# Reordering of the per-pair schedule across ScalarE, VectorE and TensorE: near and far HGRN scores, retention scores, value eviction and the ada-gate reduction

A Trainium2 kernel in raw Bass, reviewed for correctness before it was run.

## The reference

~~~python
import jax, jax.numpy as jnp
from jax import lax
import numpy as np
import math
D_MODEL = 1024
BATCH = 1
SEQ = 512
DEPTH = 1
HG_HEADS = 8
HG_DK = 128
HG_DV = D_MODEL // HG_HEADS
HG_CHUNK = 64
RET_HEADS = 8
RET_DV = D_MODEL // RET_HEADS
RET_DK = RET_DV // 2
RET_CHUNK = 128
ROPE_BASE = 10000.0
EPS = 1e-6
HG_Q = HG_HEADS * HG_DK
HG_V = HG_HEADS * HG_DV
RET_Q = RET_HEADS * RET_DK
RET_V = RET_HEADS * RET_DV
SPLITS = [HG_Q, HG_Q, HG_V, HG_V, RET_Q, RET_Q, RET_V, RET_V, D_MODEL, D_MODEL]
D_IN = sum(SPLITS)
def rms_norm(x, g):
    xf = x.astype(jnp.float32)
    y = xf * lax.rsqrt(jnp.mean(xf * xf, axis=-1, keepdims=True) + EPS)
    return (y * g.astype(jnp.float32)).astype(x.dtype)
def head_rms_norm(o, g):
    H, d = o.shape[-2], o.shape[-1]
    y = o * lax.rsqrt(jnp.mean(o * o, axis=-1, keepdims=True) + EPS)
    y = y * g.astype(jnp.float32).reshape(H, d)
    return y.reshape(o.shape[0], o.shape[1], H * d)
def rotary(t, pos):
    dk = t.shape[-1]
    inv_freq = 1.0 / (ROPE_BASE ** jnp.linspace(0.0, 1.0, dk // 2, dtype=jnp.float32))
    ang = pos.astype(jnp.float32)[:, None] * inv_freq[None, :]
    cos = jnp.cos(ang)[None, :, None, :]
    sin = jnp.sin(ang)[None, :, None, :]
    t1, t2 = t[..., : dk // 2], t[..., dk // 2:]
    return jnp.concatenate([t1 * cos - t2 * sin, t1 * sin + t2 * cos], axis=-1)
def hgrn2_chunkwise(q, fpre, v, lb):
    B, L, H, dk = q.shape
    dv = v.shape[-1]
    C = HG_CHUNK
    N = L // C
    q = jax.nn.silu(q)
    lbh = lb.astype(jnp.float32).reshape(H, dk)
    f = lbh + (1.0 - lbh) * jax.nn.sigmoid(fpre)
    k = 1.0 - f
    logf = jnp.log(f)
    def to_chunks(t):
        return t.reshape(B, N, C, H, t.shape[-1]).transpose(1, 0, 3, 2, 4)
    mask = jnp.tril(jnp.ones((C, C), dtype=bool))[:, :, None]
    def step(S, inp):
        qc, kc, lfc, vc = inp
        b = jnp.cumsum(lfc, axis=2)
        inter = jnp.einsum('bhtd,bhde->bhte', qc * jnp.exp(b), S)
        diff = b[:, :, :, None, :] - b[:, :, None, :, :]
        decay = jnp.exp(jnp.where(mask, diff, -jnp.inf))
        A = jnp.einsum('bhtsd,bhsd->bhts', qc[:, :, :, None, :] * decay, kc)
        intra = jnp.einsum('bhts,bhse->bhte', A, vc)
        b_last = b[:, :, -1:, :]
        S_new = jnp.exp(b_last[:, :, 0, :])[..., None] * S + jnp.einsum(
            'bhsd,bhse->bhde', kc * jnp.exp(b_last - b), vc)
        return S_new, inter + intra
    S0 = jnp.zeros((B, H, dk, dv), jnp.float32)
    _, o = lax.scan(step, S0, (to_chunks(q), to_chunks(k), to_chunks(logf), to_chunks(v)))
    return o.transpose(1, 0, 3, 2, 4).reshape(B, L, H, dv)
def retention_chunkwise(q, k, v):
    B, L, H, dk = q.shape
    dv = v.shape[-1]
    C = RET_CHUNK
    N = L // C
    log_gamma = jnp.log(1.0 - jnp.exp2(-5.0 - jnp.arange(H, dtype=jnp.float32)))
    k = k * (dk ** -0.5)
    qc = q.reshape(B, N, C, H, dk).transpose(0, 3, 1, 2, 4)
    kc = k.reshape(B, N, C, H, dk).transpose(0, 3, 1, 2, 4)
    vc = v.reshape(B, N, C, H, dv).transpose(0, 3, 1, 2, 4)
    idx = jnp.arange(C, dtype=jnp.float32)
    rel = idx[:, None] - idx[None, :]
    Dm = jnp.where(rel >= 0, jnp.exp(log_gamma[:, None, None] * jnp.maximum(rel, 0.0)), 0.0)
    scores = jnp.einsum('bhnid,bhnjd->bhnij', qc, kc) * Dm[:, None]
    intra = jnp.einsum('bhnij,bhnje->bhnie', scores, vc)
    zeta = jnp.exp(log_gamma[:, None] * (C - 1.0 - idx))
    chunk_state = jnp.einsum('bhnjd,bhnje->bhnde', kc * zeta[:, None, :, None], vc)
    chunk_decay = jnp.exp(log_gamma * C)[None, :, None, None]
    def step(R, s):
        return chunk_decay * R + s, R
    R0 = jnp.zeros((B, H, dk, dv), jnp.float32)
    _, R_prev = lax.scan(step, R0, chunk_state.transpose(2, 0, 1, 3, 4))
    R_prev = R_prev.transpose(1, 2, 0, 3, 4)
    xi = jnp.exp(log_gamma[:, None] * (idx + 1.0))
    cross = jnp.einsum('bhnid,bhnde->bhnie', qc * xi[:, None, :, None], R_prev)
    return (intra + cross).transpose(0, 2, 3, 1, 4).reshape(B, L, H, dv)
def first_inputs(seed: int = 0) -> dict:
    key = jax.random.key(seed)
    ks = jax.random.split(key, 12)
    f32 = jnp.float32
    x = jax.random.normal(ks[0], (BATCH, SEQ, D_MODEL), f32)
    c = jax.random.normal(ks[1], (BATCH, D_MODEL), f32)
    norm_g = 1.0 + 0.05 * jax.random.normal(ks[2], (DEPTH, D_MODEL), f32)
    w_ada = 0.5 * D_MODEL ** -0.5 * jax.random.normal(ks[3], (DEPTH, D_MODEL, 3 * D_MODEL), f32)
    b_ada = 0.02 * jax.random.normal(ks[4], (DEPTH, 3 * D_MODEL), f32)
    w_in = D_MODEL ** -0.5 * jax.random.normal(ks[5], (DEPTH, D_MODEL, D_IN), f32)
    hg_lb_logits = 0.5 * jax.random.normal(ks[6], (DEPTH + 1, HG_Q), f32)
    hg_norm_g = 1.0 + 0.05 * jax.random.normal(ks[7], (DEPTH, HG_V), f32)
    ret_norm_g = 1.0 + 0.05 * jax.random.normal(ks[8], (DEPTH, RET_V), f32)
    w_out = D_MODEL ** -0.5 * jax.random.normal(ks[9], (DEPTH, D_MODEL, D_MODEL), f32)
    final_g = 1.0 + 0.05 * jax.random.normal(ks[10], (D_MODEL,), f32)
    return {"x": x, "c": c, "norm_g": norm_g, "w_ada": w_ada, "b_ada": b_ada,
            "w_in": w_in, "hg_lb_logits": hg_lb_logits, "hg_norm_g": hg_norm_g,
            "ret_norm_g": ret_norm_g, "w_out": w_out, "final_g": final_g}
def first_block(x, c, norm_g, w_ada, b_ada, w_in, hg_lb_logits, hg_norm_g, ret_norm_g, w_out, final_g):
    B, L, D = x.shape
    pos = jnp.arange(L, dtype=jnp.int32)
    lower_bounds = jnp.cumsum(jax.nn.softmax(hg_lb_logits.astype(jnp.float32), axis=0), axis=0)
    offsets = np.cumsum([0] + SPLITS)[1:-1].tolist()
    for layer in range(DEPTH):
        mod = jax.nn.silu(c) @ w_ada[layer] + b_ada[layer]
        shift, scale, gate = jnp.split(mod[:, None, :], 3, axis=-1)
        h = rms_norm(x, norm_g[layer]) * (1.0 + scale) + shift
        proj = h @ w_in[layer]
        (hq, hf, hi, hz, rq, rk, rv, rz, ga, gb) = jnp.split(proj, offsets, axis=-1)
        f32 = jnp.float32
        oA = hgrn2_chunkwise(hq.astype(f32).reshape(B, L, HG_HEADS, HG_DK),
                             hf.astype(f32).reshape(B, L, HG_HEADS, HG_DK),
                             hi.astype(f32).reshape(B, L, HG_HEADS, HG_DV),
                             lower_bounds[layer])
        uA = head_rms_norm(oA, hg_norm_g[layer]) * jax.nn.silu(hz.astype(f32))
        qB = rotary(rq.astype(f32).reshape(B, L, RET_HEADS, RET_DK), pos)
        kB = rotary(rk.astype(f32).reshape(B, L, RET_HEADS, RET_DK), pos)
        oB = retention_chunkwise(qB, kB, rv.astype(f32).reshape(B, L, RET_HEADS, RET_DV))
        uB = head_rms_norm(oB, ret_norm_g[layer]) * jax.nn.silu(rz.astype(f32))
        m = (jax.nn.sigmoid(ga.astype(f32)) * uA + jax.nn.sigmoid(gb.astype(f32)) * uB).astype(x.dtype)
        x = x + gate * (m @ w_out[layer])
    return rms_norm(x, final_g)
DEPTH_2 = 2
N_A_LAYERS = DEPTH_2 // 2
N_B_LAYERS = DEPTH_2 - N_A_LAYERS
CONV_WIDTH = 31
HEAD_DIM = 64
N_HEADS = D_MODEL // HEAD_DIM
N_KV_HEADS = N_HEADS // 4
GROUP = N_HEADS // N_KV_HEADS
WINDOW = 128
BLOCK = 128
N_BUCKETS = 32
MAX_DISTANCE = 128
D_FF = -(-8 * D_MODEL // (3 * 256)) * 256
NEG_INF = -1e30
def rmsnorm(x, g):
    xf = x.astype(jnp.float32)
    xf = xf * lax.rsqrt(jnp.mean(xf * xf, axis=-1, keepdims=True) + EPS)
    return (xf * g.astype(jnp.float32)).astype(x.dtype)
def layernorm(x, g, b):
    xf = x.astype(jnp.float32)
    mu = jnp.mean(xf, axis=-1, keepdims=True)
    var = jnp.mean(jnp.square(xf - mu), axis=-1, keepdims=True)
    y = (xf - mu) * lax.rsqrt(var + EPS) * g.astype(jnp.float32) + b.astype(jnp.float32)
    return y.astype(x.dtype)
def swiglu_ffn(x, w_up, w_down):
    gate, up = jnp.split(x @ w_up, 2, axis=-1)
    return (jax.nn.silu(gate) * up) @ w_down
def conformer_conv(x, w_pw1, b_pw1, w_dw, b_dw, ln_g, ln_b, w_pw2, b_pw2):
    a = jax.nn.glu(x @ w_pw1 + b_pw1, axis=-1)
    y = lax.conv_general_dilated(
        a, w_dw[:, None, :].astype(a.dtype), window_strides=(1,),
        padding=((CONV_WIDTH - 1, 0),),
        dimension_numbers=('NWC', 'WIO', 'NWC'),
        feature_group_count=D_MODEL) + b_dw
    y = jax.nn.silu(layernorm(y, ln_g, ln_b))
    return y @ w_pw2 + b_pw2
def t5_causal_bucket(dist):
    max_exact = N_BUCKETS // 2
    d = jnp.maximum(dist, 0)
    log_ratio = jnp.log(jnp.maximum(d, 1).astype(jnp.float32) / max_exact) / math.log(MAX_DISTANCE / max_exact)
    large = max_exact + (log_ratio * (N_BUCKETS - max_exact)).astype(jnp.int32)
    large = jnp.minimum(large, N_BUCKETS - 1)
    return jnp.where(d < max_exact, d, large)
def banded_sink_attention(q, k, v, sinks, rel_bias):
    B, S = q.shape[0], q.shape[1]
    nb = S // BLOCK
    qb = q.reshape(B, nb, BLOCK, N_KV_HEADS, GROUP, HEAD_DIM)
    kb = k.reshape(B, nb, BLOCK, N_KV_HEADS, HEAD_DIM)
    vb = v.reshape(B, nb, BLOCK, N_KV_HEADS, HEAD_DIM)
    pad = ((0, 0), (1, 0), (0, 0), (0, 0), (0, 0))
    k_band = jnp.concatenate([jnp.pad(kb, pad)[:, :-1], kb], axis=2)
    v_band = jnp.concatenate([jnp.pad(vb, pad)[:, :-1], vb], axis=2)
    s = jnp.einsum('bnqhgd,bnkhd->bnhgqk', qb, k_band,
                   preferred_element_type=jnp.float32) * (HEAD_DIM ** -0.5)
    qi = jnp.arange(BLOCK, dtype=jnp.int32)
    kj = jnp.arange(2 * BLOCK, dtype=jnp.int32)
    dist = qi[:, None] + BLOCK - kj[None, :]
    in_window = (dist >= 0) & (dist < WINDOW)
    bias = rel_bias.astype(jnp.float32)[t5_causal_bucket(dist)]
    bias = jnp.transpose(bias, (2, 0, 1)).reshape(N_KV_HEADS, GROUP, BLOCK, 2 * BLOCK)
    key_pos = (jnp.arange(nb, dtype=jnp.int32)[:, None] - 1) * BLOCK + kj[None, :]
    mask = in_window[None, :, :] & (key_pos >= 0)[:, None, :]
    s = jnp.where(mask[None, :, None, None], s + bias, NEG_INF)
    sink = sinks.astype(jnp.float32).reshape(N_KV_HEADS, GROUP, 1, 1)
    m = jnp.maximum(jnp.max(s, axis=-1, keepdims=True), sink)
    p = jnp.exp(s - m)
    probs = p / (jnp.sum(p, axis=-1, keepdims=True) + jnp.exp(sink - m))
    o = jnp.einsum('bnhgqk,bnkhd->bnqhgd', probs.astype(v.dtype), v_band)
    return o.reshape(B, S, N_HEADS * HEAD_DIM)
def second_inputs(seed: int = 0) -> dict:
    key = jax.random.key(seed)
    ks = jax.random.split(key, 24)
    f32 = jnp.float32
    D, HD, KVD = D_MODEL, N_HEADS * HEAD_DIM, N_KV_HEADS * HEAD_DIM
    nrm = lambda k, shape, scale: jax.random.normal(k, shape, f32) * scale
    gain = lambda k, shape: 1.0 + 0.05 * jax.random.normal(k, shape, f32)
    return {
        "x": jax.random.normal(ks[0], (BATCH, SEQ, D), f32),
        "norm_mix": gain(ks[1], (DEPTH_2, D)),
        "norm_ffn": gain(ks[2], (DEPTH_2, D)),
        "conv_w_pw1": nrm(ks[3], (N_A_LAYERS, D, 2 * D), D ** -0.5),
        "conv_b_pw1": nrm(ks[4], (N_A_LAYERS, 2 * D), 0.02),
        "conv_w_dw": nrm(ks[5], (N_A_LAYERS, CONV_WIDTH, D), CONV_WIDTH ** -0.5),
        "conv_b_dw": nrm(ks[6], (N_A_LAYERS, D), 0.02),
        "conv_ln_g": gain(ks[7], (N_A_LAYERS, D)),
        "conv_ln_b": nrm(ks[8], (N_A_LAYERS, D), 0.02),
        "conv_w_pw2": nrm(ks[9], (N_A_LAYERS, D, D), D ** -0.5),
        "conv_b_pw2": nrm(ks[10], (N_A_LAYERS, D), 0.02),
        "norm_kv": gain(ks[11], (D,)),
        "w_kv": nrm(ks[12], (D, 2 * KVD), D ** -0.5),
        "w_q": nrm(ks[13], (N_B_LAYERS, D, HD), D ** -0.5),
        "w_o": nrm(ks[14], (N_B_LAYERS, HD, D), HD ** -0.5),
        "sinks": nrm(ks[15], (N_B_LAYERS, N_HEADS), 0.5),
        "rel_bias": nrm(ks[16], (N_BUCKETS, N_HEADS), 0.5),
        "ffn_w_up": nrm(ks[17], (DEPTH_2, D, 2 * D_FF), D ** -0.5),
        "ffn_w_down": nrm(ks[18], (DEPTH_2, D_FF, D), D_FF ** -0.5),
        "norm_final": gain(ks[19], (D,)),
    }
def second_block(x, norm_mix, norm_ffn, conv_w_pw1, conv_b_pw1, conv_w_dw, conv_b_dw,
              conv_ln_g, conv_ln_b, conv_w_pw2, conv_b_pw2, norm_kv, w_kv, w_q, w_o,
              sinks, rel_bias, ffn_w_up, ffn_w_down, norm_final):
    B, S = x.shape[0], x.shape[1]
    h = x
    k_shared = v_shared = None
    for l in range(DEPTH_2):
        if l < N_A_LAYERS:
            i = l
            h = h + conformer_conv(rmsnorm(h, norm_mix[l]), conv_w_pw1[i], conv_b_pw1[i],
                                   conv_w_dw[i], conv_b_dw[i], conv_ln_g[i], conv_ln_b[i],
                                   conv_w_pw2[i], conv_b_pw2[i])
        else:
            if l == N_A_LAYERS:
                kv = rmsnorm(h, norm_kv) @ w_kv
                k_flat, v_flat = jnp.split(kv, 2, axis=-1)
                k_shared = k_flat.reshape(B, S, N_KV_HEADS, HEAD_DIM)
                v_shared = v_flat.reshape(B, S, N_KV_HEADS, HEAD_DIM)
            j = l - N_A_LAYERS
            q = (rmsnorm(h, norm_mix[l]) @ w_q[j]).reshape(B, S, N_HEADS, HEAD_DIM)
            attn = banded_sink_attention(q, k_shared, v_shared, sinks[j], rel_bias)
            h = h + attn @ w_o[j]
        h = h + swiglu_ffn(rmsnorm(h, norm_ffn[l]), ffn_w_up[l], ffn_w_down[l])
    return rmsnorm(h, norm_final)
def setup_inputs(seed=0):
    out = dict(first_inputs(seed))
    for name, value in second_inputs(seed + 1).items():
        if name != "x":
            out[name + "_2"] = value
    return out
def reference(
    x, c, norm_g, w_ada, b_ada, w_in, hg_lb_logits, hg_norm_g, ret_norm_g, w_out, final_g,
    norm_mix_2, norm_ffn_2, conv_w_pw1_2, conv_b_pw1_2, conv_w_dw_2, conv_b_dw_2, conv_ln_g_2,
    conv_ln_b_2, conv_w_pw2_2, conv_b_pw2_2, norm_kv_2, w_kv_2, w_q_2, w_o_2, sinks_2,
    rel_bias_2, ffn_w_up_2, ffn_w_down_2, norm_final_2,
):
    x = first_block(
        x, c, norm_g, w_ada, b_ada, w_in, hg_lb_logits, hg_norm_g, ret_norm_g, w_out, final_g,
    )
    return second_block(
        x, norm_mix_2, norm_ffn_2, conv_w_pw1_2, conv_b_pw1_2, conv_w_dw_2, conv_b_dw_2,
        conv_ln_g_2, conv_ln_b_2, conv_w_pw2_2, conv_b_pw2_2, norm_kv_2, w_kv_2, w_q_2, w_o_2,
        sinks_2, rel_bias_2, ffn_w_up_2, ffn_w_down_2, norm_final_2,
    )
_drawn_inputs = setup_inputs
def setup_inputs(seed=0):
    import zlib
    import numpy as np
    out = dict(_drawn_inputs(seed))
    spreads = {}
    factors = {'norm_g': 3.268,
     'b_ada': 3.12,
     'hg_lb_logits': 7.003,
     'hg_norm_g': 8.0,
     'ret_norm_g': 8.0,
     'conv_b_pw1_2': 3.627,
     'conv_ln_b_2': 3.868,
     'norm_kv_2': 4.274,
     'sinks_2': 8.0}
    for name, (base, spread) in spreads.items():
        noise = np.random.default_rng([zlib.crc32(name.encode()), seed]).standard_normal(out[name].shape)
        drawn = base * np.exp(spread * noise) if base else spread * noise
        out[name] = __import__('jax').numpy.asarray(drawn.astype(out[name].dtype))
    for name, factor in factors.items():
        out[name] = (out[name] * factor).astype(out[name].dtype)
    return out
~~~

## The kernel before

This version passed the check below.

Parts that the change does not touch are left out, as marked.

~~~python
from contextlib import ExitStack
import numpy as np
import concourse.bass as bass
from concourse import mybir
F32 = mybir.dt.float32
F32R = mybir.dt.float32r
I32 = mybir.dt.int32
ACT = mybir.ActivationFunctionType
ALU = mybir.AluOpType
AX_X = mybir.AxisListType.X
P = 128
T = 512
D = 1024
KC = D // P
NT = T // P
SLOTS = 4
EPS = 1e-6
HEADS = 8
PAIRS = HEADS // 2
LEVELS = 7
TINY = 1e-19
RET_DK = 64
ROT_HALF = RET_DK // 2
TAPS = 31
PAD = TAPS - 1
FF_CHUNKS = 22
FF_PARTS = (8, 8, 6)
AH = 16
KVH = 4
HD = 64
BAND = 256
REACH = 383
NEG = -1e30
ADA_CHUNKS = 2 * KC
DVE_CONV = 5
GLU_LOOP = DVE_CONV // 2
PE_CONV = KC - DVE_CONV
TAP_GROUP = 8
TAP_GROUPS = -(-TAPS // TAP_GROUP)
PAIR_CHUNKS = 20
GATE_CHUNKS = (8, 9)
# ... lines 42 to 56 left out
START, QUADS = phase_starts()
VEC = {}
# ... lines 59 to 65 left out
VECS = _at
CONSTS = 16 * 5
LN = "natural_log"
PAIR_STEPS = 39
FIRST_LOW = 2
LAST_LOW = 2
# ... lines 72 to 90 left out
def program(nc, weights, ada_in, c_in, xT, vec_in, sinks_in, rel_in, ret_tab, lvl_in, eye_in, tri_in, hot_in, ident_in,
            rel_scratch, outT):
    ctx = ExitStack()
    with ctx:
        def sb(name, shape, dt=F32, where=ctx):
            return where.enter_context(nc.sbuf_tensor(name, shape, dt))
        def sem(name):
            return ctx.enter_context(nc.semaphore(name))
# ... lines 99 to 186 left out
        gps = ctx.enter_context(nc.psum_tensor("gps", [P, SLOTS, T], F32))
        aps = ctx.enter_context(nc.psum_tensor("aps", [P, 4, T], F32))
# ... lines 189 to 281 left out
        FAR = ((0, 0, 3), (1, 3, 5), (2, 5, 6))
        LEVEL_BANKS = ((0, 1), (2, 3), (4, 5), (6,))
        PREP_SPLIT = 2
        RMS_MIX, RMS_FIRST, RMS_LN, RMS_FF0, RMS_ATTN, RMS_FF1, RMS_LAST = range(7)
        SUMS = {}
        USED = {}
# ... lines 288 to 291 left out
        U_LV = (0, 15)
        U_SC = (7, 22)
        U_AV = ((11, 12), (26, 27))
        U_NORM = ((13, 14), (28, 29))
        USES = (8, 8, 7, 7)
# ... lines 297 to 325 left out
        def _(pool):
            TT = nc.gpsimd.tensor_tensor
# ... lines 328 to 365 left out
            with pool.Fori(0, GLU_LOOP) as i:
                I = i + START["pw1"]
# ... lines 368 to 374 left out
            I = START["pw1"] + GLU_LOOP
# ... lines 376 to 428 left out
        def _(act):
            own = Steps(act, act_own)
            def w_high(I, j):
                act.wait_ge(raw_in[j], I * 16 + 16)
                act.wait_ge(tile_done[j], I + 1)
                nc.scalar.copy(w_hi[:, j, :], w_raw[:, j, :]).then_inc(hi_ready[j], 1)
            def ahead(I, j):
                if not isinstance(I, int) or I * SLOTS + j + 3 < QUADS * SLOTS:
                    w_high(I + (j + 3) // SLOTS, (j + 3) % SLOTS)
# ... lines 438 to 473 left out
            with act.Fori(0, PAIRS) as p:
                def at(c):
                    return p * (PAIR_CHUNKS // SLOTS) + (START["pairs"] + c // SLOTS)
                def chunk(c):
                    ahead(at(c), c % SLOTS)
                    return full(at(c), c % SLOTS)
                def bank(u):
# ... lines 481 to 487 left out
                def far_scores(e):
                    u = U_LV[e] + 5
                    nc.scalar.copy(at_h[:, P:T], bank(u)[:, 0:3 * P]).then_inc(taken[u % 4], 1)
                    b = bank(u + 1)
# ... lines 492 to 501 left out
                        nc.scalar.activation(dst[:], bank(u), ACT.Ln, bias=eps_col[:], scale=1.0 / P)\
                            .then_inc(taken[u % 4], 1)
                    for r, dst in enumerate((lnv, rstd)):
                        u = U_NORM[e][r]
                        act.wait_ge(taken[u % 4], p * USES[u % 4] + (u // 4 + 2))
                        nc.scalar.activation(dst[:], dst[:], ACT.Exp, scale=-0.5).then_inc(hnorm, 1)
                for e in range(2):
                    nc.scalar.activation(forget[:, e, :], chunk(e), ACT.Sigmoid).then_inc(evicted[e], 1)
                act.wait_ge(gates_used, p * 4 + 1)
                for e in range(2):
                    nc.scalar.activation(sq[:, e, :], chunk(2 + e), ACT.Sigmoid).then_inc(q_sig, 1)
                tables()
                act.wait_ge(f_ready, p + 1)
                nc.scalar.activation(forget[:], forget[:], ACT.Ln).then_inc(logf_ready, 1)
                act.wait_ge(mixed_ready, p * 2 + 1)
                act.dma_start(gates[:], ret_tab[bass.ds(p, 1)].rearrange("a p n t -> p (a n) t")).then_inc(tabs_in, 16)
                ahead(at(4), 0)
                decays(0)
                def values(c, r):
                    full(at(c + 1), (c + 1) % SLOTS)
                    act.sem_inc(tile_done[c % SLOTS], 1)
                    for n in range(2):
                        b = gps[:, (c + n) % SLOTS, :]
                        nc.scalar.copy(val[:, 2 * n:2 * n + 2, r, :], b.rearrange("p (t v) -> p t v", t=2))\
                          .then_inc(evicted[(c + n) % SLOTS], 1)
                values(4, 0)
                for n in range(2):
                    b = full(at(6 + n), 2 + n)
                    nc.scalar.copy(rqk[:, n, :], b)
                    for r in range(0, P, ROT_HALF):
                        o = r ^ ROT_HALF
                        last = nc.scalar.copy(unit[o:o + ROT_HALF, n, :], b[r:r + ROT_HALF, :])
                    last.then_inc(evicted[2 + n], 1)
                    ahead(at(7 + n), (7 + n) % SLOTS)
                ahead(at(9), 1)
                far_scores(0)
                ahead(at(10), 2)
                decays(1)
                values(10, 1)
                ahead(at(11), 3)
                def gate_product(c, e, first):
                    b = chunk(c) if c < PAIR_CHUNKS - 1 else full(at(c), c % SLOTS)
                    if first:
                        k = c - 12 if c == 12 or c == 13 else c - 14
                        if c >= 16:
                            act.wait_ge(gates_used, p * 4 + (1 + e + 1))
                        nc.scalar.activation(sq[:, e, :], b, ACT.Sigmoid).then_inc(gate_sig, 1)
                    else:
                        act.wait_ge(evicted[(c - 2) % SLOTS], at(c - 2) + 2)
                        nc.scalar.activation(sq[:, e, :], b, ACT.Sigmoid).then_inc(evicted[c % SLOTS], 1)
                gate_product(12, 0, True)
                gate_product(13, 1, True)
                head_square(0, 0)
                gate_product(14, 0, False)
                head_square(0, 1)
                gate_product(15, 1, False)
                tables()
                head_rstd(0)
                gate_product(16, 0, True)
                far_scores(1)
                gate_product(17, 1, True)
                head_square(1, 0)
                head_square(1, 1)
                gate_product(18, 0, False)
                ahead(at(19), 3)
                tables()
                head_rstd(1)
                nc.scalar.preload_act_table(ACT.Sigmoid)
                gate_product(19, 1, False)
            act.dma_start(res[:], xT.rearrange("(k p) t -> p k t", p=P)).then_inc(res_in, 16)
            for c in range(KC):
                if c in (0, KC - 1):
                    act.wait_ge(mixed_ready, 2 * PAIRS + (0 if c == 0 else 1))
                nc.scalar.copy(xa_hi[:, c, :], mixed[:, c, :]).then_inc(m_hi, 1)
            act.dma_start(hot[:], hot_in).then_inc(hot_in_sem, 16)
# ... lines 577 to 579 left out
            def residual(phase, n, gain=None, dst=None, double=None):
                tables()
                for c in range(KC):
                    ahead(START[phase] + c // SLOTS, c % SLOTS)
                    act.wait_ge(evicted[c % SLOTS], START[phase] + c // SLOTS + 2)
                    if gain is not None:
# ... lines 586 to 603 left out
            def glu_halves(I, n, c):
                ahead(I, 2 * n)
                ahead(I, 2 * n + 1)
                at = bass.ds(c, 1)
                full(I, 2 * n)
# ... lines 609 to 615 left out
            with act.Fori(0, GLU_LOOP) as i:
                I = i + START["pw1"]
# ... lines 618 to 657 left out
            def ffn(layer, hidden, n_next, gain=None, dst=None):
                for part, n in enumerate(FF_PARTS):
                    f0 = layer * FF_CHUNKS + sum(FF_PARTS[:part])
                    with act.Fori(0, n // 2) as i:
                        I = i + START[f"up{layer}{part}"]
                        for m in range(2):
                            ahead(I, 2 * m)
                            act.wait_ge(evicted[2 * m], I + 2)
                            nc.scalar.activation(sq[:, m, :], sq[:, m, :], ACT.Silu).then_inc(silu_ready, 1)
                            ahead(I, 2 * m + 1)
                            act.wait_ge(ff_ready, i * 2 + (f0 + m + 1))
                            nc.scalar.copy(hidden[:, bass.ds(i * 2 + m, 1), :], hbuf[:, 2 * m:2 * m + 1, :]).then_inc(ff_hi, 1)
                    if part < len(FF_PARTS) - 1:
                        with act.Fori(0, KC // SLOTS) as i:
                            for j in range(SLOTS):
                                ahead(i + START[f"down{layer}{part}"], j)
                residual(f"down{layer}{len(FF_PARTS) - 1}", n_next, gain, dst)
            ffn(0, xa_hi, RMS_ATTN, lambda c: vcol("norm_kv", c), xb_hi)
            I = START["kv"]
            ahead(I, 0)
            for c in range(KC):
                gain_high(xa_hi, c, lambda c: vcol("norm_mix", KC + c))
            ahead(I, 1)
            act.wait_ge(sum_done, SUMS[RMS_ATTN])
            own.done(nc.scalar.activation(r_col[:, 0, :], aps[:, 2, 0:NT], ACT.Ln, bias=eps_col[:], scale=1.0 / D))
            own.done(nc.scalar.activation(r_col[:, 1, :], r_col[:, 0, :], ACT.Exp, scale=-0.5))
            rms_finish(RMS_ATTN)
            ahead(I, 2)
            full(I, 3)
            act.sem_inc(tile_done[2], 1)
            ahead(I, 3)
            for t in range(NT):
                ins = nc.scalar.mul(vtok[:, t, :], gps[:, 2 + t // 2, (t % 2) * 2 * P:(t % 2 + 1) * 2 * P], r_col[:, 1, t:t + 1])
# ... lines 691 to 711 left out
            for c in range(KC + 1):
                if c < KC:
                    ahead(START["q"] + c // SLOTS, c % SLOTS)
                if c >= 1:
                    attention_out(c - 1)
# ... lines 717 to 723 left out
        def _(dve):
            own = Steps(dve, dve_own)
            TT, TS, STT = nc.vector.tensor_tensor, nc.vector.tensor_scalar, nc.vector.scalar_tensor_tensor
# ... lines 727 to 796 left out
            with dve.Fori(0, PAIRS) as p:
# ... lines 798 to 800 left out
                def chunk(c):
                    return full(at(c), c % SLOTS)
                def was_evicted(c):
                    dve.wait_ge(evicted[c % SLOTS], at(c) + 2)
                def bank(u):
                    dve.wait_ge(bank_full[u % 4], p * USES[u % 4] + (u // 4 + 1))
                    return aps[:, u % 4, :]
                def was_taken(u):
                    dve.wait_ge(taken[u % 4], p * USES[u % 4] + (u // 4 + 2))
                def exponents(e):
                    x = cum[:, e, :]
                    for level in range(LEVELS):
                        left, right, mid = halves(x, level)
                        to_left, to_right, _ = halves(kt[:, level, :], level)
                        TT(to_left, mid, left, ALU.subtract)
                        TT(to_right, right, mid, ALU.subtract)
                    tiles = x.rearrange("p (t s) -> p t s", s=P)
                    TT(hbuf[:, 0, :].rearrange("p (t s) -> p t s", s=P),
                       tiles[:, :, P - 1:P].to_broadcast([P, NT, P]), tiles, ALU.subtract).then_inc(exps_ready, 1)
                def decayed(e):
                    dve.wait_ge(decay_ready, p * 2 + (e + 1))
                    qe, ke, grow = q[:, e, :], key[:, e, :], hbuf[:, 1, :]
                    def keys(l0, l1):
                        TT(kt[:, l0:l1, :], kt[:, l0:l1, :], ke[:, None, :].to_broadcast([P, l1 - l0, T]), ALU.mult)\
                            .then_inc(prep_done, 1)
                    for level in range(LEVELS):
                        _, right, _ = halves(qe, level)
                        _, dec, _ = halves(kt[:, level, :], level)
                        h = (P >> level) // 2
                        own.mark(TT(qt[:, level, :].rearrange("p (n h) -> p n h", h=h), right, dec, ALU.mult))
                    own.wait()
                    keys(0, PREP_SPLIT)
                    keys(PREP_SPLIT, LEVELS)
                    TT(k_far[:, :, :], ke[:, 0:3 * P].rearrange("p (t s) -> p t s", s=P),
                       hbuf[:, 0, 0:3 * P].rearrange("p (t s) -> p t s", s=P), ALU.mult)
                    TT(q_far[:, 0, :], qe[:, P:2 * P], grow[:, P:2 * P], ALU.mult)
                    TT(q_far[:, 3, :], qe[:, 2 * P:3 * P], grow[:, 2 * P:3 * P], ALU.mult)
                    own.done(TT(q_far[:, 5, :], qe[:, 3 * P:], grow[:, 3 * P:], ALU.mult))
                    TS(q_far[:, 1, :], q_far[:, 3, :], grow[:, 2 * P - 1:2 * P], None, ALU.mult)
                    own.done(TS(q_far[:, 4, :], q_far[:, 5, :], grow[:, 3 * P - 1:3 * P], None, ALU.mult))
                    TS(q_far[:, 2, :], q_far[:, 4, :], grow[:, 2 * P - 1:2 * P], None, ALU.mult).then_inc(prep_done, 1)
                def near_scores(e):
                    u = U_LV[e]
                    for n, levels in enumerate(LEVEL_BANKS):
                        b = bank(u + n)
                        dve.sem_inc(passed, 1)
                        for m, level in enumerate(levels):
                            h = (P >> level) // 2
                            out = diag(at_h).rearrange("p t (n s) -> p t n s", s=2 * h)[:, :, :, h:]
                            mask = lvl_mask[:, level, :].rearrange("p (n h) -> p n h", h=h)[:, None, :, :]
                            data = b[:, m * T // 2:(m + 1) * T // 2].rearrange("p (t n h) -> p t n h", t=NT, h=h)
                            ins = nc.vector.copy_predicated(out, mask.to_broadcast([P, NT, P // 2 // h, h]), data)
                            if m < len(levels) - 1:
                                own.done(ins)
                                dve.sem_inc(passed, 1)
                            else:
                                ins.then_inc(taken[(u + n) % 4], 1)
                                was_taken(u + n)
                    u += len(LEVEL_BANKS)
                    b = bank(u)
                    dve.sem_inc(passed, 1)
                    nc.vector.copy_predicated(diag(at_h), eye_mask[:, None, :].to_broadcast([P, NT, P]),
                                              b.rearrange("p (t s) -> p t s", s=P)).then_inc(taken[u % 4], 1)
                def causal(e):
                    for j in range(NT):
                        u = U_SC[e] + j
                        n = T - j * P
                        TT(at_r[:, j * (T + P):(j + 1) * T], bank(u)[:, 0:n], tri[:, 0:n], ALU.mult).then_inc(taken[u % 4], 1)
                def normalize(e, r, dst):
                    u = U_AV[e][r]
                    dve.wait_ge(hnorm, p * 4 + (2 * e + r + 1))
                    TT(dst, aps[:, u % 4, :], (lnv, rstd)[r][:], ALU.mult).then_inc(taken[u % 4], 1)
                    was_taken(u)
                def z_gate(c, e, r, gain):
                    dve.wait_ge(gate_sig, p * 4 + (2 * r + e + 1))
                    STT(gates[:, 2 * r + e, :], gps[:, c % SLOTS, :], vdyn(gain, p * 2 + e), sq[:, e, :],
                        ALU.mult, ALU.mult).then_inc(evicted[c % SLOTS], 1)
                def branch_gate(c, e, r):
                    was_evicted(c)
                    was_evicted(c - 2)
                    TT(gates[:, 2 * r + e, :], gates[:, 2 * r + e, :], sq[:, e, :], ALU.mult).then_inc(gates_used, 1)
                for e in range(2):
                    was_evicted(e)
                    own.mark(TS(forget[:, e, :], forget[:, e, :], one_minus[:, bass.ds(p * 2 + e, 1)],
                                lower[:, bass.ds(p * 2 + e, 1)], ALU.mult, ALU.add))
                own.wait()
                own.done(TS(key[:], forget[:], -1.0, 1.0, ALU.mult, ALU.add))
                TS(forget[:], forget[:], TINY, None, ALU.max).then_inc(f_ready, 1)
                for e in range(2):
                    dve.wait_ge(q_sig, p * 2 + (e + 1))
                    TT(q[:, e, :], gps[:, 2 + e, :], sq[:, e, :], ALU.mult).then_inc(evicted[2 + e], 1)
                dve.wait_ge(logf_ready, p + 1)
                for e in range(2):
                    own.mark(nc.vector.tensor_tensor_scan(cum[:, e, :], reset[:], forget[:, e, :], 0.0, ALU.mult, ALU.add))
                own.wait()
                exponents(0)
                for e in range(2):
                    was_evicted(2 + e)
                decayed(0)
                for e in range(2):
                    c = GATE_CHUNKS[e]
                    dve.wait_ge(raw_in[c % SLOTS], at(c) * 16 + 16)
                    own.done(nc.vector.tensor_tensor_reduce(
                        hbuf[:, 2:4, :].rearrange("p e t -> p (e t)"), w_raw[:, c % SLOTS, :], silu_c, op0=ALU.mult, op1=ALU.add,
                        scale=1.0, scalar=0.0, accum_out=gate_sum[:, e:e + 1]))
                    dve.sem_inc(hi_ready[c % SLOTS], 1)
                    dve.sem_inc(lo_ready[c % SLOTS], 1)
                    TT(mod[:, bass.ds(p * 2 + (2 * KC + e), 1)], gate_sum[:, e:e + 1], vdyn("b_ada", p * 2 + (2 * KC + e)),
                       ALU.add)
                near_scores(0)
                for e in range(2):
                    was_evicted(4 + e)
                    dve.sem_inc(evicted[e], 1)
                dve.wait_ge(tabs_in, p * 16 + 16)
                for n in range(2):
                    was_evicted(6 + n)
                    own.mark(TT(unit[:, n, :], unit[:, n, :], gates[:, 2 * n + 1, :], ALU.mult))
                    own.done(TT(rqk[:, n, :], rqk[:, n, :], gates[:, 2 * n, :], ALU.mult))
                    TT(rqk[:, n, :], rqk[:, n, :], unit[:, n, :], ALU.add).then_inc(rot_ready, 1)
                dve.wait_ge(rot_ready, p * 2 + 2)
                bank(U_LV[0] + 6)
                exponents(1)
                decayed(1)
                causal(0)
                z_gate(12, 0, 0, "hg_norm_g")
                z_gate(13, 1, 0, "hg_norm_g")
                branch_gate(14, 0, 0)
                branch_gate(15, 1, 0)
                normalize(0, 0, unit[:, 0, :])
                normalize(0, 1, unit[:, 1, :])
                dve.wait_ge(gates_used, p * 4 + 3)
                def take_norm(e, r):
                    own.done(TT(gates[:, 2 * r + e, :], gates[:, 2 * r + e, :], unit[:, r, :], ALU.mult))
                take_norm(0, 0)
                z_gate(16, 0, 1, "ret_norm_g")
                near_scores(1)
                was_evicted(16)
                take_norm(0, 1)
                z_gate(17, 1, 1, "ret_norm_g")
                causal(1)
                branch_gate(18, 0, 1)
                dve.wait_ge(gates_used, p * 4 + 4)
                TT(mixed[:, bass.ds(p * 2, 1), :], gates[:, 0:1, :], gates[:, 2:3, :], ALU.add).then_inc(mixed_ready, 1)
                normalize(1, 0, unit[:, 0, :])
                take_norm(1, 0)
                was_evicted(17)
                normalize(1, 1, unit[:, 1, :])
                take_norm(1, 1)
                branch_gate(19, 1, 1)
                dve.wait_ge(gates_used, p * 4 + 5)
                TT(mixed[:, bass.ds(p * 2 + 1, 1), :], gates[:, 1:2, :], gates[:, 3:4, :], ALU.add).then_inc(mixed_ready, 1)
                own.leave(PAIRS)
            dve.wait_ge(m_lo, FIRST_LOW)
            for c in range(FIRST_LOW, KC):
                dve.wait_ge(m_hi, c + 1)
                dve.wait_ge(mixed_ready, 2 * PAIRS + 1)
                TT(xa_lo[:, c, :], mixed[:, c, :], xa_hi[:, c, :].bitcast(F32), ALU.subtract).then_inc(m_lo, 1)
            nc.vector.memset(rel[32:33, :], NEG).then_inc(rel_copied, 1)
            nc.vector.memset(glu[:, :, 0:PAD], 0.0)
            taps = vec[:, VEC["w_dw"]:VEC["w_dw"] + TAP_GROUPS * TAP_GROUP * KC].rearrange("p (k c) -> p k c", c=KC)
            dve.wait_ge(taps_high, 1)
            TT(tap_lo[:], taps[:, :, DVE_CONV:], tap_hi[:].bitcast(F32), ALU.subtract).then_inc(taps_ready, 1)
            dve.wait_ge(res_in, 16)
            for j in range(2):
                dve.wait_ge(evicted[2 + j], START["w_out"] + 1)
            def residual(phase, n, scale=None, shift=None, build=None, double=False):
                def add_squares(m):
                    dve.wait_ge(sq_ready, KC * n + m + 1)
                    if m > 1:
                        dve.wait_ge(sq_used, USED[n] + m - 1)
                    ins = TT(lnv[:], sq[:, 0, :] if m == 1 else lnv[:], sq[:, m % 2, :], ALU.add)
# ... lines 972 to 1005 left out
            def convolve(chunks):
# ... lines 1007 to 1010 left out
                for k in range(TAPS):
                    for n, c in enumerate(chunks):
                        out, src = conv[:, bass.ds(c, 1), :], glu[:, bass.ds(c, 1), k:k + T]
                        w = vdyn("w_dw", c + k * KC)
                        own.wait(own.local - len(chunks) + 1)
                        if k == 0:
                            own.mark(TS(out, src, w, vdyn("b_dw", c), ALU.mult, ALU.add))
# ... lines 1018 to 1043 left out
            def ffn(layer, hidden_hi, hidden_lo, norm, n_next, build=None):
                dve.wait_ge(rstd_ready, norm + 1)
                for part, n in enumerate(FF_PARTS):
                    f0 = layer * FF_CHUNKS + sum(FF_PARTS[:part])
                    with dve.Fori(0, n // 2) as i:
                        I = i + START[f"up{layer}{part}"]
                        for m in range(2):
# ... lines 1051 to 1058 left out
                            TT(hidden_lo[:, bass.ds(i * 2 + m, 1), :], hbuf[:, 2 * m:2 * m + 1, :],
                               hidden_hi[:, bass.ds(i * 2 + m, 1), :].bitcast(F32), ALU.subtract).then_inc(ff_lo, 1)
                    if part < len(FF_PARTS) - 1:
                        with dve.Fori(0, KC // SLOTS) as i:
                            for j in range(SLOTS):
                                r = res[:, bass.ds(i * SLOTS + j, 1), :]
                                full(i + START[f"down{layer}{part}"], j)
                                TT(r, gps[:, j:j + 1, :], r, ALU.add).then_inc(evicted[j], 1)
                residual(f"down{layer}{len(FF_PARTS) - 1}", n_next, build=build)
            ffn(0, xa_hi, xa_lo, RMS_FF0, RMS_ATTN, (X_KV, lambda c: vcol("norm_kv", c), xb_hi, xb_lo))
            for c in range(KC):
# ... lines 1070 to 1116 left out
        def _(pe):
# ... lines 1118 to 1163 left out
            def sum_running(n, double=False, columns=False):
                pe.wait_ge(sq_used, USED[n] + KC - 2)
                pe.wait_ge(sq_ready, KC * n + KC)
                mm(aps[:, 0, :], ones[:], lnv[:], start=True, stop=False)
                last = mm(aps[:, 0, :], ones[:], sq[:, 1, :], start=False, stop=True)
                if double:
                    mm(aps[:, 1, :], ones[:], hbuf[:, 2, :], start=True, stop=False)
                    last = mm(aps[:, 1, :], ones[:], hbuf[:, 1, :], start=False, stop=True)
                if columns:
                    for t in range(NT):
                        tok = slice(t * P, (t + 1) * P)
                        mm(aps[:, 2, t:t + 1], lnv[:, tok], ones[:, 0:1], start=True, stop=False)
                        last = mm(aps[:, 2, t:t + 1], sq[:, 1, tok], ones[:, 0:1], start=False, stop=True)
                last.then_inc(sum_done, 1)
            def x_wait(b):
                return lambda k: pe.wait_ge(x_ready, KC * b + k + 1)
            xa, xb = (xa_hi, xa_lo), (xb_hi, xb_lo)
            pe.wait_ge(made, 1)
            for c in range(KC):
                sum_squares(RMS_MIX, c)
            for k in range(KC - 3):
                for c in range(3):
                    dense(START["pairs"], c, xa, operand=x_wait(X_MIX) if c == 0 else None, part=(k, k + 1))
            for c in range(3):
                dense(START["pairs"], c, xa, operand=x_wait(X_MIX) if c == 0 else None, part=(KC - 3, KC))
            def pair(p):
                def at(c):
                    return p * (PAIR_CHUNKS // SLOTS) + (START["pairs"] + c // SLOTS)
                def feature(c):
                    dense(at(c), c % SLOTS, xa)
                def bank(u):
                    pe.wait_ge(taken[u % 4], p * USES[u % 4] + (u // 4 + 1))
                    return aps[:, u % 4, :]
                def was_taken(u):
                    pe.wait_ge(taken[u % 4], p * USES[u % 4] + (u // 4 + 2))
                def hgrn_scores(e):
                    u = U_LV[e]
                    for n, levels in enumerate(LEVEL_BANKS):
                        if n < 2:
                            pe.wait_ge(prep_done, p * 6 + (3 * e + n + 1))
                        b = bank(u + n)
                        for m, level in enumerate(levels):
                            for t in range(NT):
                                h = P // 2
                                o = m * T // 2 + t * h
                                last = mm(b[:, o:o + h], kt[:, level, t * P:(t + 1) * P], qt[:, level, t * h:(t + 1) * h],
                                          start=True, stop=True)
                        last.then_inc(bank_full[(u + n) % 4], 1)
                    u += len(LEVEL_BANKS)
                    b = bank(u)
                    for t in range(NT):
                        s = slice(t * P, (t + 1) * P)
                        last = mm(b[:, s], key[:, e, s], q[:, e, s], start=True, stop=True)
                    last.then_inc(bank_full[u % 4], 1)
                    pe.wait_ge(prep_done, p * 6 + (3 * e + 3))
                    b = bank(u + 1)
                    mm(b[:, 0:3 * P], k_far[:, 0, :], q_far[:, 0:3, :].rearrange("p n t -> p (n t)"), start=True, stop=True)\
                        .then_inc(bank_full[(u + 1) % 4], 1)
                    b = bank(u + 2)
                    mm(b[:, 0:2 * P], k_far[:, 1, :], q_far[:, 3:5, :].rearrange("p n t -> p (n t)"), start=True, stop=True)
                    mm(b[:, 2 * P:3 * P], k_far[:, 2, :], q_far[:, 5, :], start=True, stop=True)\
                        .then_inc(bank_full[(u + 2) % 4], 1)
                def ret_scores(e):
                    pe.wait_ge(rot_ready, p * 2 + 2)
                    rows = slice(e * RET_DK, (e + 1) * RET_DK)
                    for j in range(NT):
                        u = U_SC[e] + j
                        mm(bank(u)[:, 0:T - j * P], rqk[rows, 1, j * P:(j + 1) * P], rqk[rows, 0, j * P:],
                           start=True, stop=True).then_inc(bank_full[u % 4], 1)
                def attend(e, r):
                    if r == 0:
                        for u in range(U_LV[e], U_LV[e] + 7):
                            if u >= U_LV[e] + 3:
                                was_taken(u)
                    else:
                        for j in range(NT):
                            was_taken(U_SC[e] + j)
                    u = U_AV[e][r]
                    b, at_x = bank(u), (at_h, at_r)[r]
                    for n in range(2):
                        c = (4, 10)[r] + n
                        pe.wait_ge(evicted[c % SLOTS], at(c) + 2)
                    for j in range(NT):
                        last = mm(b[:, j * P:], val[:, j, r, e * P:(e + 1) * P], at_x[:, j * (T + P):(j + 1) * T],
                                  start=j == 0, stop=j == NT - 1)
                    last.then_inc(bank_full[u % 4], 1)
                def head_sum(e, r):
                    u = U_NORM[e][r]
                    pe.wait_ge(osq_ready, p * 4 + (2 * e + r + 1))
                    mm(bank(u), ones[:], hbuf[:, 2 + r, :], start=True, stop=True).then_inc(bank_full[u % 4], 1)
                if isinstance(p, int):
                    feature(3)
                    pe.wait_ge(consts_in, CONSTS)
                else:
                    for c in range(4):
                        feature(c)
                dense_tokens(at(4), 0, xa)
                feature(6)
                feature(7)
                hgrn_scores(0)
                for c in GATE_CHUNKS:
                    pe.sem_inc(tile_done[c % SLOTS], 1)
                dense_tokens(at(10), 2, xa)
                feature(12)
                feature(13)
                ret_scores(0)
                attend(0, 0)
                feature(14)
                attend(0, 1)
                head_sum(0, 0)
                feature(15)
                head_sum(0, 1)
                feature(16)
                hgrn_scores(1)
                feature(17)
                ret_scores(1)
                attend(1, 0)
                attend(1, 1)
                feature(18)
                head_sum(1, 0)
                head_sum(1, 1)
                feature(19)
            pair(0)
            with pe.Fori(1, PAIRS) as p:
                pair(p)
            def layer(phase, x, blocks=KC, operand=None, first=0):
                for c in range(first, KC):
                    dense(START[phase] + c // SLOTS, c % SLOTS, x, blocks, operand if c == 0 else None)
            def layer_then(phase, quads, x, operand, between):
                I = START[phase]
                for j in range(SLOTS):
                    dense(I, j, x, operand=operand if j == 0 else None)
                    if j == 0:
                        between()
                with pe.Fori(1, quads) as i:
                    for j in range(SLOTS):
                        dense(i + I, j, x)
            dense_behind(START["w_out"], 0, xa, lambda k: pe.wait_ge(m_hi, k + 1), lambda k: pe.wait_ge(m_lo, k + 1))
            layer("w_out", xa, first=1)
            pe.wait_ge(hot_in_sem, 32)
            pe.wait_ge(rel_copied, 1)
            mm(aps[0:AH, 3, 0:REACH + 1], rel[:], hot[:], start=True, stop=True).then_inc(rel_full, 1)
            layer_then("pw1", KC // 2, xb, x_wait(X_CONV_IN), lambda: sum_running(RMS_FIRST, double=True))
            for m in range(PE_CONV):
                pe.wait_ge(glu_low, m + 1)
                if m >= 2:
                    pe.wait_ge(conv_copied, m - 1)
                k0 = first_group(m) * TAP_GROUP
                for k in range(k0, TAPS):
# ... lines 1313 to 1330 left out
            def ffn(layer_n, b, norm, x, hidden):
                for part, n in enumerate(FF_PARTS):
# ... lines 1333 to 1341 left out
                    down = f"down{layer_n}{part}"
                    if part < len(FF_PARTS) - 1:
                        with pe.Fori(0, KC // SLOTS) as i:
                            for j in range(SLOTS):
# ... lines 1346 to 1349 left out
            I = START["kv"]
# ... lines 1351 to 1369 left out
            def band_values(c):
# ... lines 1371 to 1378 left out
                for e in range(2):
                    pe.wait_ge(pt_ready, 2 * c + e + 1)
                    g = 2 * (c // 4) + e
                    for n in range(NT):
                        tiles = [(n, 0)] if n == 0 else [(n - 1, 2 * n - 1), (n, 2 * n)]
                        for m, (kb, x) in enumerate(tiles):
                            last = mm(gps[e * HD:(e + 1) * HD, (c + 3) % SLOTS, n * P:(n + 1) * P], vtok[:, kb, g * HD:(g + 1) * HD],
                                      pT[:, e, x, :], start=m == 0, stop=m == len(tiles) - 1)
                last.then_inc(o_full, 1)
            for c in range(KC):
# ... lines 1389 to 1411 left out
def weight_stream(w_ada, w_in, w_out, pw1, pw2, w_kv, w_q, w_o, up, down):
# ... lines 1413 to 1434 left out
    for layer in range(2):
# ... lines 1436 to 1441 left out
        for n in FF_PARTS:
# ... lines 1443 to 1445 left out
            f += n
    assert len(out) == QUADS * SLOTS
    return np.stack([chunk(w) for w in out])
def ada_chunks(w_ada):
    order = [n for c in range(KC) for n in (KC + c, c)]
    return np.stack([np.ascontiguousarray(w_ada[:, c * P:(c + 1) * P].T) for c in order])
def shape_constants():
# ... lines 1453 to 1455 left out
    cos, sin = (np.tile(f(ang.astype(np.float64)).T, (2, 1)) for f in (np.cos, np.sin))
# ... lines 1457 to 1485 left out
def kernel(**inputs):
# ... lines 1487 to 1509 left out
    aps = {k: nc.dram_tensor(f"{k}_dram", v.shape, mybir.dt.from_np(v.dtype), kind="ExternalInput").ap()
           for k, v in arrays.items()}
    scratch = nc.dram_tensor("rel_scratch_dram", (AH, P, REACH + 1), F32, kind="Internal").ap()
    outT = nc.dram_tensor("outT_dram", (D, T), F32, kind="ExternalOutput").ap()
# ... lines 1514 to 1517 left out
~~~

## The change

The change shortens stalls inside the loop over head pairs. The HGRN score work is split into a level part (`hgrn_levels` / `near_levels`) and a remainder (`hgrn_rest` / `near_eye`), so TensorE can run the retention value projection between them and issue `ret_scores(0)` before `feature(13)`. VectorE does the ada-gate reduction while ScalarE computes the first decays, and it runs `exponents(1)`, `near_eye(0)` and `causal(0)` before `decayed(1)`. ScalarE evicts the retention values before the far scores. The arithmetic is meant to stay the same.

~~~diff
--- before.py
+++ after.py
@@ -533,13 +533,13 @@
                         last = nc.scalar.copy(unit[o:o + ROT_HALF, n, :], b[r:r + ROT_HALF, :])
                     last.then_inc(evicted[2 + n], 1)
                     ahead(at(7 + n), (7 + n) % SLOTS)
                 ahead(at(9), 1)
+                values(10, 1)
                 far_scores(0)
                 ahead(at(10), 2)
+                ahead(at(11), 3)
                 decays(1)
-                values(10, 1)
-                ahead(at(11), 3)
                 def gate_product(c, e, first):
                     b = chunk(c) if c < PAIR_CHUNKS - 1 else full(at(c), c % SLOTS)
                     if first:
                         k = c - 12 if c == 12 or c == 13 else c - 14
@@ -838,9 +838,9 @@
                     own.done(TT(q_far[:, 5, :], qe[:, 3 * P:], grow[:, 3 * P:], ALU.mult))
                     TS(q_far[:, 1, :], q_far[:, 3, :], grow[:, 2 * P - 1:2 * P], None, ALU.mult)
                     own.done(TS(q_far[:, 4, :], q_far[:, 5, :], grow[:, 3 * P - 1:3 * P], None, ALU.mult))
                     TS(q_far[:, 2, :], q_far[:, 4, :], grow[:, 2 * P - 1:2 * P], None, ALU.mult).then_inc(prep_done, 1)
-                def near_scores(e):
+                def near_levels(e):
                     u = U_LV[e]
                     for n, levels in enumerate(LEVEL_BANKS):
                         b = bank(u + n)
                         dve.sem_inc(passed, 1)
@@ -855,9 +855,10 @@
                                 dve.sem_inc(passed, 1)
                             else:
                                 ins.then_inc(taken[(u + n) % 4], 1)
                                 was_taken(u + n)
-                    u += len(LEVEL_BANKS)
+                def near_eye(e):
+                    u = U_LV[e] + len(LEVEL_BANKS)
                     b = bank(u)
                     dve.sem_inc(passed, 1)
                     nc.vector.copy_predicated(diag(at_h), eye_mask[:, None, :].to_broadcast([P, NT, P]),
                                               b.rearrange("p (t s) -> p t s", s=P)).then_inc(taken[u % 4], 1)
@@ -894,11 +895,8 @@
                     own.mark(nc.vector.tensor_tensor_scan(cum[:, e, :], reset[:], forget[:, e, :], 0.0, ALU.mult, ALU.add))
                 own.wait()
                 exponents(0)
                 for e in range(2):
-                    was_evicted(2 + e)
-                decayed(0)
-                for e in range(2):
                     c = GATE_CHUNKS[e]
                     dve.wait_ge(raw_in[c % SLOTS], at(c) * 16 + 16)
                     own.done(nc.vector.tensor_tensor_reduce(
                         hbuf[:, 2:4, :].rearrange("p e t -> p (e t)"), w_raw[:, c % SLOTS, :], silu_c, op0=ALU.mult, op1=ALU.add,
@@ -906,9 +904,12 @@
                     dve.sem_inc(hi_ready[c % SLOTS], 1)
                     dve.sem_inc(lo_ready[c % SLOTS], 1)
                     TT(mod[:, bass.ds(p * 2 + (2 * KC + e), 1)], gate_sum[:, e:e + 1], vdyn("b_ada", p * 2 + (2 * KC + e)),
                        ALU.add)
-                near_scores(0)
+                for e in range(2):
+                    was_evicted(2 + e)
+                decayed(0)
+                near_levels(0)
                 for e in range(2):
                     was_evicted(4 + e)
                     dve.sem_inc(evicted[e], 1)
                 dve.wait_ge(tabs_in, p * 16 + 16)
@@ -917,12 +918,13 @@
                     own.mark(TT(unit[:, n, :], unit[:, n, :], gates[:, 2 * n + 1, :], ALU.mult))
                     own.done(TT(rqk[:, n, :], rqk[:, n, :], gates[:, 2 * n, :], ALU.mult))
                     TT(rqk[:, n, :], rqk[:, n, :], unit[:, n, :], ALU.add).then_inc(rot_ready, 1)
                 dve.wait_ge(rot_ready, p * 2 + 2)
+                exponents(1)
+                near_eye(0)
+                causal(0)
                 bank(U_LV[0] + 6)
-                exponents(1)
                 decayed(1)
-                causal(0)
                 z_gate(12, 0, 0, "hg_norm_g")
                 z_gate(13, 1, 0, "hg_norm_g")
                 branch_gate(14, 0, 0)
                 branch_gate(15, 1, 0)
@@ -932,9 +934,10 @@
                 def take_norm(e, r):
                     own.done(TT(gates[:, 2 * r + e, :], gates[:, 2 * r + e, :], unit[:, r, :], ALU.mult))
                 take_norm(0, 0)
                 z_gate(16, 0, 1, "ret_norm_g")
-                near_scores(1)
+                near_levels(1)
+                near_eye(1)
                 was_evicted(16)
                 take_norm(0, 1)
                 z_gate(17, 1, 1, "ret_norm_g")
                 causal(1)
@@ -1195,9 +1198,9 @@
                     pe.wait_ge(taken[u % 4], p * USES[u % 4] + (u // 4 + 1))
                     return aps[:, u % 4, :]
                 def was_taken(u):
                     pe.wait_ge(taken[u % 4], p * USES[u % 4] + (u // 4 + 2))
-                def hgrn_scores(e):
+                def hgrn_levels(e):
                     u = U_LV[e]
                     for n, levels in enumerate(LEVEL_BANKS):
                         if n < 2:
                             pe.wait_ge(prep_done, p * 6 + (3 * e + n + 1))
@@ -1208,9 +1211,10 @@
                                 o = m * T // 2 + t * h
                                 last = mm(b[:, o:o + h], kt[:, level, t * P:(t + 1) * P], qt[:, level, t * h:(t + 1) * h],
                                           start=True, stop=True)
                         last.then_inc(bank_full[(u + n) % 4], 1)
-                    u += len(LEVEL_BANKS)
+                def hgrn_rest(e):
+                    u = U_LV[e] + len(LEVEL_BANKS)
                     b = bank(u)
                     for t in range(NT):
                         s = slice(t * P, (t + 1) * P)
                         last = mm(b[:, s], key[:, e, s], q[:, e, s], start=True, stop=True)
@@ -1259,23 +1263,25 @@
                         feature(c)
                 dense_tokens(at(4), 0, xa)
                 feature(6)
                 feature(7)
-                hgrn_scores(0)
+                hgrn_levels(0)
                 for c in GATE_CHUNKS:
                     pe.sem_inc(tile_done[c % SLOTS], 1)
                 dense_tokens(at(10), 2, xa)
+                hgrn_rest(0)
                 feature(12)
+                ret_scores(0)
                 feature(13)
-                ret_scores(0)
                 attend(0, 0)
                 feature(14)
                 attend(0, 1)
                 head_sum(0, 0)
                 feature(15)
                 head_sum(0, 1)
                 feature(16)
-                hgrn_scores(1)
+                hgrn_levels(1)
+                hgrn_rest(1)
                 feature(17)
                 ret_scores(1)
                 attend(1, 0)
                 attend(1, 1)
~~~

## The check

The check is the build for the chip, then a run in the instruction-level simulator with its race detector on. The run must end, and the outputs must be finite and agree with the reference within bounds. The ways it can end:

A. it passes
B. a data race: two accesses to the same memory (SBUF, PSUM or DRAM) that nothing orders, a PSUM bank conflict among them
C. a semaphore race: a wait that different increments can meet, or an increment or clear that is not ordered with a wait and can change what the wait sees
D. deadlock or hang: instructions wait on each other for ever, whether the build finds the cycle, the simulator stops, or the run times out
E. NaN or inf turns up in an output or on the way
F. wrong values: finite, but they differ from the reference by more than the check allows
G. a read of memory that was never written or still holds another tile's data, or an access out of bounds
H. the build refuses the kernel: no space, an operand or instruction that the hardware rules do not allow, or a check of the builder such as low-precision accumulation
I. the chip stops the program with an error

## The review, before the run

Per pair, the `aps` uses of e=0 are u=0..3 (levels), 4 (eye), 5 and 6 (far), 7..10 (retention scores), 11 and 12 (attend), 13 and 14 (head sums). The bank is u%4.

**Reuse of `kt`, `qt`, `k_far`, `q_far` (highest risk).** `bank(U_LV[0] + 6)` used to stand before `exponents(1)` and now stands after it.
- `exponents(1)` writes `kt` and `hbuf[:, 0]`. TensorE reads `kt` only in `hgrn_levels(0)`. `near_levels(0)` has already waited `bank(u + n)` for n=0..3, so every level matmul is complete.
- `hgrn_rest(0)` reads `key`, `q`, `k_far` and `q_far`, none of which `exponents(1)` writes.
- `decayed(1)` overwrites `k_far` and `q_far`. It stays behind `bank(U_LV[0] + 6)`, and `causal(0)` has by then waited for u=10 on the same bank.
- ScalarE's `decays(1)` rewrites `kt` and `hbuf` rows 0 and 1. It follows `exps_ready`, which VectorE raises after `decayed(0)` has read them.

**Deadlock.** The new order, engine by engine:
- TensorE: levels(0), `tile_done` for chunks 8 and 9, `dense_tokens(at(10))`, rest(0), feature 12, `ret_scores(0)`, feature 13, attend.
- ScalarE: w_high(12), `values(10, 1)`, `far_scores(0)`, w_high(13), w_high(14), `decays(1)`, `gate_product(12)`.
- VectorE: reduction, `decayed(0)`, levels(0), rotation, `exponents(1)`, `near_eye(0)`, `causal(0)`, `decayed(1)`.

Each wait points backwards:
- w_high(12) needs TensorE past levels(0) and raw chunk 12, which VectorE's `lo_ready` for chunk 8 releases.
- `values(10, 1)` needs `dense_tokens(10)`, whose hi halves come from `ahead` of 7 and 8.
- rest(0) needs u=0, 1, 2 taken and the third `prep_done`.
- `ret_scores(0)` needs u=3 and 4 from VectorE, u=5 and 6 from ScalarE, and `rot_ready`.
- w_high(14) needs `tile_done[2]` for chunk 10, which ScalarE raises itself in `values(10, 1)`.
- `decays(1)` needs only `exponents(1)`, which no longer waits for the far banks.

**Moved reduction.** It waits `raw_in` for chunks 8 and 9. Those loads should follow lo(4) and lo(5), whose hi halves ScalarE makes in `chunk(1)` and `chunk(2)`, before `q_sig`. That needs nothing from `decayed(0)`. Its scratch `hbuf[:, 2:4]` was last read by `head_sum(1, r)` of the previous pair, closed by the `hnorm` waits in `normalize`. The next writer, `head_square(0, 0)`, comes after attend. `gate_sum` is read after `own.done`.

**Counts.**
- VectorE own steps are 3+2+18+2+6+4+4 = 39 = `PAIR_STEPS`.
- `prep_done` is still 3 per e, 6 per pair.
- `taken` and `bank_full` still see 8, 8, 7 and 7 uses, in ascending u per bank.
- `passed` still gets 8 per e, and each `copy_predicated` keeps its preceding `sem_inc`.

**Semaphores with two incrementers.**
- `hi_ready[0]` and `hi_ready[1]` come from ScalarE and VectorE. VectorE's step for chunk 8 follows raw 8, lo 4 and hi 4, so it cannot stand in for chunk 4.
- On `tile_done[0]`, ScalarE's step for chunk 4 and TensorE's for chunk 8 were already mutually unordered. The visible later wait, w_high(12), needs both and runs on ScalarE after its own step.

**`at_h`, `at_r`, `val`.** `near_eye(0)` follows `was_taken` of u=3, so the overlapping predicated writes are ordered. `attend(0, 0)` waits u=3..6, and `attend(0, 1)` waits u=7..10 plus the eviction of chunks 10 and 11. Their readers in the previous pair are closed by the norm chain.

**PSUM.** u=4 is written after u=0 is taken, and u=8 after the eye is taken. `values(10, 1)` reads `gps` slots 2 and 3 while feature 12 writes slot 0. No accumulation group is left open across the reorder.

**Build and numerics.** All calls of `near_scores` and `hgrn_scores` are replaced, and both new halves define `u`. No operand shape, dtype or expression changes.

**Least trust:** `exponents(1)` ahead of the far-bank wait, together with the unseen GpSimd and DMA order behind raw chunks 8 and 9. The visible waits close the first.

Chances: A 88%, B 4%, C 2%, D 4%, E 0.3%, F 1%, G 0.3%, H 0.3%, I 0.1%.

Forecast: A.

## The result

The version failed with a semaphore race.

~~~text
SemaphoreRace: PE (I-5087) increments semaphore 113:tile_done1 from 3 to 4 and is not ordered after Activation (I-562)'s wait for it >= 3, which can be met by PE (I-4999) (incremented it to 3) and also by this update: on hardware the wait may pass after either.
~~~

## The repair

A later version passed the same check. Against the failing version:

~~~diff
--- before.py
+++ after.py
@@ -1260,18 +1260,19 @@
                     pe.wait_ge(consts_in, CONSTS)
                 else:
                     for c in range(4):
                         feature(c)
                 dense_tokens(at(4), 0, xa)
                 feature(6)
                 feature(7)
                 hgrn_levels(0)
                 for c in GATE_CHUNKS:
+                    pe.wait_ge(evicted[c % SLOTS], at(c - 4) + 2)
                     pe.sem_inc(tile_done[c % SLOTS], 1)
                 dense_tokens(at(10), 2, xa)
                 hgrn_rest(0)
                 feature(12)
                 ret_scores(0)
                 feature(13)
                 attend(0, 0)
                 feature(14)
                 attend(0, 1)
~~~

## Why

**The fault.** The lines are in `pair` on TensorE:

`hgrn_levels(0)`
`for c in GATE_CHUNKS:`
`pe.sem_inc(tile_done[c % SLOTS], 1)`

Chunks 8 and 9 are the ada-gate chunks. TensorE computes nothing for them and only steps the counts, so that the slots stay in step.

**The count on `tile_done[1]`.** The chunks of slot 1 are 1, 5, 9, 13 and 17. `w_high` waits `tile_done[j]` for `I + 1`, so the count appears to start at one. The bodies of `full`, `dense_tokens` and `phase_starts` are left out. The count below takes `START["pairs"]` as 0 and takes `full` to wait for `I + 2`; both fit the message.

In the first pair, chunk 1 brings the count to 2 and chunk 5 to 3. The bare increment for chunk 9 brings it to 4. On ScalarE, `values(4, 0)` calls `full(at(c + 1), (c + 1) % SLOTS)`, which is `full(at(5), 1)`, a wait for 1 + 2 = 3. ScalarE makes no hi half for chunk 9: no printed line calls `ahead(at(6), 2)`, so `w_high` puts no wait for 3 on this semaphore. The message therefore names the wait for chunk 5, the TensorE increment for chunk 5 (to 3) and the one for chunk 9 (3 to 4).

**Why nothing orders them.** After `hgrn_levels(0)` TensorE has waited for the first two `prep_done` steps and for the four level banks. The `prep_done` steps go back through `decay_ready` to `decays(0)` on ScalarE. `values(4, 0)` stands after `decays(0)` on ScalarE, so this chain does not reach its wait. TensorE may raise the count to 4 while ScalarE has not yet come to its wait for 3.

**What the change moved.** The two increments used to follow all of `hgrn_scores(0)`. That included the third `prep_done` wait and the `taken` waits for uses 4, 5 and 6. The split put those into `hgrn_rest(0)`, after the increments.

**The repair.** It adds one line: `pe.wait_ge(evicted[c % SLOTS], at(c - 4) + 2)`. For c = 9 this is the eviction of chunk 5. That step is attached to the `nc.scalar.copy(val[...])` instructions, which come after `full(at(5), 1)` on ScalarE. The increment to 4 is then ordered after the wait for 3. For c = 8 the line waits for the eviction of chunk 4, so TensorE's step on `tile_done[0]` also follows ScalarE's `act.sem_inc(tile_done[c % SLOTS], 1)`. The message does not mention that semaphore.

This is a real ordering. It adds no cycle: the eviction needs chunk 5 from TensorE, which `dense_tokens(at(4), 0, xa)` issued earlier. The repaired version passed.

The repair leaves the other moves as they were: the earlier `values(10, 1)`, the earlier reduction, `exponents(1)` ahead of the far-bank wait, `near_eye(0)`, `causal(0)` and the earlier `ret_scores(0)`. They are not needed to explain the message.

**Not settled.** The version before the change passed, yet the visible lines show no complete chain from ScalarE's wait to the old place of the increments. The moved waits lead to VectorE's `decayed(0)` and level work. Whether putting the increments back after `hgrn_rest(0)` would also pass is not run.

## On a chip

Harm on a chip looks unlikely: chunk 5's increment comes earlier on the same engine, the Trainium skill's page "TensorE: Matmul & The Clock Gate" says matmuls complete in program order, and a count of 4 still satisfies a wait for 3 with chunk 5 done. The opening left is that a semaphore operation runs on the sequencer and is no completion signal for matmuls in flight ("PSUM — Partial Sum Buffer"), but 28 level matmuls and two features stand between. No run on a chip is shown.

## The review in hindsight

The review listed the moved increments in TensorE's order ("levels(0), `tile_done` for chunks 8 and 9") and used that order to close the deadlock question. Its section on semaphores covered only those with two incrementing engines. For `tile_done` it took slot 0 alone: "ScalarE's step for chunk 4 and TensorE's for chunk 8 were already mutually unordered. The visible later wait, w_high(12), needs both".

Two things seem to have been assumed there. One was that only waits after the increment matter; the faulty wait is an earlier one that may still be pending. The other was that whatever held before the change still held, although the split had taken the third `prep_done` wait and three `taken` waits from in front of these increments.

Slot 1 needed the same short count: chunk 5 makes 3, `full(at(5), 1)` in `values(4, 0)` waits for 3, and the bare increment for chunk 9 makes 4. The next question was what TensorE waits for that ScalarE signals after that wait. `hgrn_levels(0)` goes back no further than `decays(0)`, which precedes `values(4, 0)`.

The place given least trust, `exponents(1)` ahead of the far-bank wait, is left as it was by the repair. Case C was given 2%.

## What to carry to other kernels

When a bare semaphore increment moves earlier, or the waits in front of it move behind it, look for every lower wait on that semaphore that may still be pending on another engine. A chain from that wait to the increment settles it. A single incrementing engine is not enough for this race check: here both increments came from TensorE. A wait on the consumer's own signal, such as the eviction that follows its wait, gives the order directly.
